# Moving the high/low split of the six early output-projection rows (attention and Fourier) from ScalarE and VectorE to GpSimd

A Trainium2 kernel in raw Bass, reviewed for correctness before it was run.

## The reference

~~~python
import math
import jax, jax.numpy as jnp
from jax import lax
import numpy as np
D_MODEL = 1024
BATCH = 1
SEQ = 128
DEPTH = 2
DEC_BATCH = 1
DEC_SEQ = 512
PAST_LEN = 128
GRID_W = 64
HEAD_DIM = 64
N_Q_HEADS = 8
N_KV_HEADS = 2
Q_PER_KV = N_Q_HEADS // N_KV_HEADS
ATTN_W = N_Q_HEADS * HEAD_DIM
KV_W = N_KV_HEADS * HEAD_DIM
WINDOW = 128
BLOCK = 128
ATTN_SCALE = 0.125
ROPE_THETA = 10000.0
NEG = -1e30
RWKV_HEADS = 4
RWKV_W = RWKV_HEADS * HEAD_DIM
DECAY_RANK = 64
ICLR_RANK = 64
GATE_RANK = 128
SHIFT_WIDTH = 3
DECAY_SCALE = 0.6065306597126334
GN_EPS = 64e-5
RWKV_IN_W = 3 * RWKV_W + GATE_RANK + 2 * DECAY_RANK + 2 * ICLR_RANK
RWKV_SPLITS = (RWKV_W, 2 * RWKV_W, 3 * RWKV_W, 3 * RWKV_W + GATE_RANK,
               3 * RWKV_W + GATE_RANK + 2 * DECAY_RANK)
FNET_GROUPS = 4
FNET_W = FNET_GROUPS * HEAD_DIM
MIX_W = ATTN_W + RWKV_W + FNET_W
IN_W = ATTN_W + 2 * KV_W + RWKV_IN_W + FNET_W
IN_SPLITS = (ATTN_W, ATTN_W + KV_W, ATTN_W + 2 * KV_W, ATTN_W + 2 * KV_W + RWKV_IN_W)
D_FF = -(-8 * D_MODEL // (3 * 256)) * 256
RMS_EPS = 1e-6
kernel_name = "hybrid_dit_gqa_rwkv7_fnet_step"
def rmsnorm(x, g):
    xf = x.astype(jnp.float32)
    y = xf * lax.rsqrt(jnp.mean(xf * xf, axis=-1, keepdims=True) + RMS_EPS)
    return (y * g.astype(jnp.float32)).astype(x.dtype)
def modulate(h, shift, scale):
    return h * (1.0 + scale) + shift
def axial_rope(x):
    T = x.shape[1]
    n_rows = T // GRID_W
    row = jnp.repeat(jnp.arange(n_rows), GRID_W)
    col = jnp.tile(jnp.arange(GRID_W), n_rows)
    half = HEAD_DIM // 2
    quarter = half // 2
    inv = ROPE_THETA ** (-jnp.arange(quarter, dtype=jnp.float32) / quarter)
    def rot(xh, pos):
        ang = pos.astype(jnp.float32)[:, None] * inv[None, :]
        cos = jnp.cos(ang)[None, :, None, :]
        sin = jnp.sin(ang)[None, :, None, :]
        x1, x2 = xh[..., :quarter], xh[..., quarter:]
        return jnp.concatenate([x1 * cos - x2 * sin, x2 * cos + x1 * sin], axis=-1)
    xf = x.astype(jnp.float32)
    out = jnp.concatenate([rot(xf[..., :half], row), rot(xf[..., half:], col)], axis=-1)
    return out.astype(x.dtype)
def softmax_with_sink(s, sink):
    sk = sink.astype(jnp.float32).reshape(N_KV_HEADS, Q_PER_KV, 1, 1)
    m = jnp.maximum(jnp.max(s, axis=-1, keepdims=True), sk)
    e = jnp.exp(s - m)
    return e / (jnp.sum(e, axis=-1, keepdims=True) + jnp.exp(sk - m))
def context_attention(q, k, v, sink):
    B, C = q.shape[:2]
    nqb = C // BLOCK
    qb = jnp.moveaxis(q.reshape(B, nqb, BLOCK, N_KV_HEADS, Q_PER_KV, HEAD_DIM), 1, 0)
    kf = k.astype(jnp.float32)
    vf = v.astype(jnp.float32)
    def one_block(qblk):
        s = jnp.einsum('bqkgd,bckd->bkgqc', qblk.astype(jnp.float32), kf) * ATTN_SCALE
        p = softmax_with_sink(s, sink)
        return jnp.einsum('bkgqc,bckd->bqkgd', p, vf)
    o = lax.map(one_block, qb)
    return jnp.moveaxis(o, 0, 1).reshape(B, C, ATTN_W).astype(q.dtype)
def latent_attention(q, k, v, k_ctx, v_ctx, sink):
    B, T = q.shape[:2]
    nb = T // BLOCK
    qb = q.reshape(B, nb, BLOCK, N_KV_HEADS, Q_PER_KV, HEAD_DIM).astype(jnp.float32)
    pad = ((0, 0), (BLOCK, BLOCK), (0, 0), (0, 0))
    kp = jnp.pad(k, pad).reshape(B, nb + 2, BLOCK, N_KV_HEADS, HEAD_DIM)
    vp = jnp.pad(v, pad).reshape(B, nb + 2, BLOCK, N_KV_HEADS, HEAD_DIM)
    kband = jnp.concatenate([kp[:, :-2], kp[:, 1:-1], kp[:, 2:]], axis=2).astype(jnp.float32)
    vband = jnp.concatenate([vp[:, :-2], vp[:, 1:-1], vp[:, 2:]], axis=2).astype(jnp.float32)
    s_lat = jnp.einsum('bnqkgd,bnskd->bnkgqs', qb, kband) * ATTN_SCALE
    s_ctx = jnp.einsum('bnqkgd,bckd->bnkgqc', qb, k_ctx.astype(jnp.float32)) * ATTN_SCALE
    qi = jnp.arange(BLOCK)[:, None]
    kj = jnp.arange(3 * BLOCK)[None, :]
    in_window = jnp.abs(kj - BLOCK - qi) <= WINDOW
    kpos = jnp.arange(nb)[:, None, None] * BLOCK - BLOCK + kj[None]
    mask = in_window[None] & (kpos >= 0) & (kpos < T)
    s_lat = jnp.where(mask[None, :, None, None], s_lat, NEG)
    p = softmax_with_sink(jnp.concatenate([s_lat, s_ctx], axis=-1), sink)
    o = (jnp.einsum('bnkgqs,bnskd->bnqkgd', p[..., :3 * BLOCK], vband)
         + jnp.einsum('bnkgqc,bckd->bnqkgd', p[..., 3 * BLOCK:], v_ctx.astype(jnp.float32)))
    return o.reshape(B, T, ATTN_W).astype(q.dtype)
def centred_shift(u, w):
    T = u.shape[1]
    half = SHIFT_WIDTH // 2
    up = jnp.pad(u, ((0, 0), (half, half), (0, 0)))
    return sum(up[:, j:j + T] * w[j] for j in range(SHIFT_WIDTH))
def rwkv_heads(t):
    return t.reshape(t.shape[:-1] + (RWKV_HEADS, HEAD_DIM))
def rwkv_scan(s0, r, w, k, v, kk, a, reverse):
    def step(S, inp):
        r_t, w_t, k_t, v_t, kk_t, a_t = inp
        S = (S * w_t[:, :, None, :]
             - jnp.einsum('bhvk,bhk->bhv', S, kk_t)[..., None] * (kk_t * a_t)[:, :, None, :]
             + v_t[..., None] * k_t[:, :, None, :])
        return S, jnp.einsum('bhvk,bhk->bhv', S, r_t)
    xs = tuple(jnp.moveaxis(t, 1, 0) for t in (r, w, k, v, kk, a))
    s_fin, ys = lax.scan(step, s0, xs, reverse=reverse)
    return s_fin, jnp.moveaxis(ys, 0, 1)
def rwkv_mix(u, s_fwd, s_bwd, p):
    B, T = u.shape[:2]
    u = centred_shift(u, p['rwkv_shift_w']).astype(jnp.float32)
    r, k, v, gd, wd, ad = jnp.split(u, RWKV_SPLITS, axis=-1)
    wd = wd.reshape(B, T, 2, DECAY_RANK)
    ad = ad.reshape(B, T, 2, ICLR_RANK)
    log_w = -DECAY_SCALE * jax.nn.sigmoid(
        p['rwkv_w0'] + jnp.einsum('btdr,drc->btdc', jnp.tanh(wd), p['rwkv_w_up']))
    a = jax.nn.sigmoid(p['rwkv_a0'] + jnp.einsum('btdr,drc->btdc', ad, p['rwkv_a_up']))
    g = jax.nn.sigmoid(gd) @ p['rwkv_g_up']
    r, k, v = rwkv_heads(r), rwkv_heads(k), rwkv_heads(v)
    kk = k * rwkv_heads(p['rwkv_k_k'])
    kk = kk * lax.rsqrt(jnp.sum(kk * kk, axis=-1, keepdims=True) + 1e-12)
    k_a = rwkv_heads(p['rwkv_k_a'])
    ys = []
    finals = []
    for d, (s0, rev) in enumerate(((s_fwd, False), (s_bwd, True))):
        a_d = rwkv_heads(a[:, :, d])
        k_d = k * (1.0 + (a_d - 1.0) * k_a)
        s_fin, y_d = rwkv_scan(s0.astype(jnp.float32), r, jnp.exp(rwkv_heads(log_w[:, :, d])),
                               k_d, v, kk, a_d, rev)
        ys.append(y_d)
        finals.append(s_fin)
    y = ys[0] + ys[1]
    mean = jnp.mean(y, axis=-1, keepdims=True)
    var = jnp.mean(jnp.square(y - mean), axis=-1, keepdims=True)
    y = ((y - mean) * lax.rsqrt(var + GN_EPS)).reshape(B, T, RWKV_W) * p['rwkv_ln_g'] + p['rwkv_ln_b']
    bonus = (jnp.sum(r * k * p['rwkv_r_k'], axis=-1, keepdims=True) * v).reshape(B, T, RWKV_W)
    return (y + bonus) * g, finals[0], finals[1]
def fourier_mix(u):
    B, T = u.shape[:2]
    z = u.astype(jnp.float32).reshape(B, T, FNET_GROUPS, HEAD_DIM)
    y = jnp.fft.fftn(z, axes=(1, 3), norm='ortho').real
    return y.reshape(B, T, FNET_W).astype(u.dtype)
def split_projection(h, w_in):
    B, T = h.shape[:2]
    q, k, v, u_rwkv, u_fnet = jnp.split(h @ w_in, IN_SPLITS, axis=-1)
    q = q.reshape(B, T, N_Q_HEADS, HEAD_DIM)
    k = k.reshape(B, T, N_KV_HEADS, HEAD_DIM)
    v = v.reshape(B, T, N_KV_HEADS, HEAD_DIM)
    return q, k, v, u_rwkv, u_fnet
def merge_and_ffn(x, o_attn, o_rwkv, o_fnet, mod, p):
    _, _, g1, sh2, sc2, g2 = mod
    o = jnp.concatenate([o_attn.astype(x.dtype), o_rwkv.astype(x.dtype), o_fnet.astype(x.dtype)],
                        axis=-1) @ p['w_out']
    x = x + g1 * o
    h = modulate(rmsnorm(x, p['norm_ffn_g']), sh2, sc2)
    gt, up = jnp.split(h @ p['ffn_w_in'], 2, axis=-1)
    return x + g2 * ((jax.nn.silu(gt) * up) @ p['ffn_w_out'])
def context_layer(x, mod_vec, p):
    mod = jnp.split(mod_vec, 6, axis=-1)
    h = modulate(rmsnorm(x, p['norm_mix_g']), mod[0], mod[1])
    q, k, v, u_r, u_f = split_projection(h, p['w_in'])
    o_attn = context_attention(q, k, v, p['attn_sink'])
    s0 = jnp.zeros((x.shape[0], RWKV_HEADS, HEAD_DIM, HEAD_DIM), jnp.float32)
    o_rwkv, s_f, s_b = rwkv_mix(u_r, s0, s0, p)
    o_fnet = fourier_mix(u_f)
    x = merge_and_ffn(x, o_attn, o_rwkv, o_fnet, mod, p)
    return x, k, v, jnp.stack([s_f, s_b], axis=1)
def latent_layer(x, mod_vec, k_ctx, v_ctx, s_ctx, p):
    mod = jnp.split(mod_vec[:, None, :], 6, axis=-1)
    h = modulate(rmsnorm(x, p['norm_mix_g']), mod[0], mod[1])
    q, k, v, u_r, u_f = split_projection(h, p['w_in'])
    o_attn = latent_attention(axial_rope(q), axial_rope(k), v, k_ctx, v_ctx, p['attn_sink'])
    o_rwkv, _, _ = rwkv_mix(u_r, s_ctx[:, 0], s_ctx[:, 1], p)
    o_fnet = fourier_mix(u_f)
    return merge_and_ffn(x, o_attn, o_rwkv, o_fnet, mod, p)
def setup_inputs(seed: int = 0) -> dict:
    key = jax.random.key(seed)
    ks = jax.random.split(key, 28)
    def n(k, shape, s):
        return s * jax.random.normal(k, shape, jnp.float32)
    L = DEPTH
    return {
        'x_prompt': n(ks[0], (BATCH, SEQ, D_MODEL), 1.0),
        'x_sample': n(ks[1], (DEC_BATCH, DEC_SEQ, D_MODEL), 1.0),
        'cache_k': n(ks[2], (DEC_BATCH, L, PAST_LEN, N_KV_HEADS, HEAD_DIM), 1.0),
        'cache_v': n(ks[3], (DEC_BATCH, L, PAST_LEN, N_KV_HEADS, HEAD_DIM), 1.0),
        'state_rwkv': n(ks[4], (DEC_BATCH, L, 2, RWKV_HEADS, HEAD_DIM, HEAD_DIM), 0.5),
        'c': n(ks[5], (DEC_BATCH, D_MODEL), 1.0),
        'c_ctx': n(ks[6], (D_MODEL,), 1.0),
        'w_ada': n(ks[7], (L, D_MODEL, 6 * D_MODEL), 0.3 * D_MODEL ** -0.5),
        'b_ada': n(ks[8], (L, 6 * D_MODEL), 0.02),
        'norm_mix_g': 1.0 + n(ks[9], (L, D_MODEL), 0.05),
        'norm_ffn_g': 1.0 + n(ks[10], (L, D_MODEL), 0.05),
        'w_in': n(ks[11], (L, D_MODEL, IN_W), D_MODEL ** -0.5),
        'w_out': n(ks[12], (L, MIX_W, D_MODEL), MIX_W ** -0.5),
        'attn_sink': n(ks[13], (L, N_Q_HEADS), 0.5),
        'rwkv_shift_w': jnp.array([0.25, 0.5, 0.25], jnp.float32)[None, :, None]
                        + n(ks[14], (L, SHIFT_WIDTH, RWKV_IN_W), 0.05),
        'rwkv_w0': jax.random.uniform(ks[15], (L, 2, RWKV_W), jnp.float32, -5.0, 1.0),
        'rwkv_w_up': n(ks[16], (L, 2, DECAY_RANK, RWKV_W), 0.1 * DECAY_RANK ** -0.5),
        'rwkv_a0': n(ks[17], (L, 2, RWKV_W), 0.5),
        'rwkv_a_up': n(ks[18], (L, 2, ICLR_RANK, RWKV_W), 0.1 * ICLR_RANK ** -0.5),
        'rwkv_g_up': n(ks[19], (L, GATE_RANK, RWKV_W), GATE_RANK ** -0.5),
        'rwkv_k_k': 0.85 + n(ks[20], (L, RWKV_W), 0.05),
        'rwkv_k_a': 1.0 + n(ks[21], (L, RWKV_W), 0.05),
        'rwkv_r_k': n(ks[22], (L, RWKV_HEADS, HEAD_DIM), 0.1),
        'rwkv_ln_g': 1.0 + n(ks[23], (L, RWKV_W), 0.05),
        'rwkv_ln_b': n(ks[24], (L, RWKV_W), 0.02),
        'ffn_w_in': n(ks[25], (L, D_MODEL, 2 * D_FF), D_MODEL ** -0.5),
        'ffn_w_out': n(ks[26], (L, D_FF, D_MODEL), D_FF ** -0.5),
        'norm_final_g': 1.0 + n(ks[27], (D_MODEL,), 0.05),
    }
def reference(x_prompt, x_sample, cache_k, cache_v, state_rwkv, c, c_ctx,
              w_ada, b_ada, norm_mix_g, norm_ffn_g, w_in, w_out, attn_sink,
              rwkv_shift_w, rwkv_w0, rwkv_w_up, rwkv_a0, rwkv_a_up, rwkv_g_up,
              rwkv_k_k, rwkv_k_a, rwkv_r_k, rwkv_ln_g, rwkv_ln_b,
              ffn_w_in, ffn_w_out, norm_final_g):
    y_p = x_prompt
    y_s = x_sample
    new_k, new_v, new_s = [], [], []
    for l in range(DEPTH):
        p = {
            'norm_mix_g': norm_mix_g[l], 'norm_ffn_g': norm_ffn_g[l],
            'w_in': w_in[l], 'w_out': w_out[l], 'attn_sink': attn_sink[l],
            'rwkv_shift_w': rwkv_shift_w[l], 'rwkv_w0': rwkv_w0[l], 'rwkv_w_up': rwkv_w_up[l],
            'rwkv_a0': rwkv_a0[l], 'rwkv_a_up': rwkv_a_up[l], 'rwkv_g_up': rwkv_g_up[l],
            'rwkv_k_k': rwkv_k_k[l], 'rwkv_k_a': rwkv_k_a[l], 'rwkv_r_k': rwkv_r_k[l],
            'rwkv_ln_g': rwkv_ln_g[l], 'rwkv_ln_b': rwkv_ln_b[l],
            'ffn_w_in': ffn_w_in[l], 'ffn_w_out': ffn_w_out[l],
        }
        mod_ctx = jax.nn.silu(c_ctx) @ w_ada[l] + b_ada[l]
        mod_lat = jax.nn.silu(c) @ w_ada[l] + b_ada[l]
        y_p, k_l, v_l, s_l = context_layer(y_p, mod_ctx, p)
        y_s = latent_layer(y_s, mod_lat, cache_k[:, l], cache_v[:, l], state_rwkv[:, l], p)
        new_k.append(k_l)
        new_v.append(v_l)
        new_s.append(s_l)
    y_prompt = rmsnorm(y_p, norm_final_g)
    y_sample = rmsnorm(y_s, norm_final_g)
    new_cache_k = jnp.stack(new_k, axis=1)
    new_cache_v = jnp.stack(new_v, axis=1)
    new_state_rwkv = jnp.stack(new_s, axis=1)
    return (y_prompt, y_sample, new_cache_k, new_cache_v, new_state_rwkv)
_drawn_inputs = setup_inputs
def setup_inputs(seed=0):
    import zlib
    import numpy as np
    out = dict(_drawn_inputs(seed))
    spreads = {}
    factors = {'cache_k': 6.656,
     'cache_v': 5.477,
     'state_rwkv': 7.99,
     'norm_ffn_g': 4.668,
     'attn_sink': 39.049,
     'rwkv_w_up': 6.491,
     'rwkv_r_k': 3.675,
     'rwkv_ln_g': 8.0,
     'rwkv_ln_b': 35.07}
    for name, (base, spread) in spreads.items():
        noise = np.random.default_rng([zlib.crc32(name.encode()), seed]).standard_normal(out[name].shape)
        drawn = base * np.exp(spread * noise) if base else spread * noise
        out[name] = __import__('jax').numpy.asarray(drawn.astype(out[name].dtype))
    for name, factor in factors.items():
        out[name] = (out[name] * factor).astype(out[name].dtype)
    return out
~~~

## The kernel before

This version passed the check below.

Parts that the change does not touch are left out, as marked.

~~~python
import math
import numpy as np
import concourse.bass as bass
from concourse import mybir
from contextlib import ExitStack
D = 1024
NC_ = 128
NL = 512
T = NL + NC_
DEPTH = 2
KT = D // 128
DFF = 2816
FT = DFF // 128
HD = 64
IN_W = 2176
CH = 64
NCH = T // CH
LCH = NL // CH
DECAY = 0.6065306597126334
GN_EPS = 64e-5
RMS_EPS = 1e-6
STREAMS = ((0, NL), (NL, T))
LEVELS = (1, 2, 4, 8, 16, 32)
S2_AT, ROPE_END = 10880, 17030
TH = T // 2
SLOTS = 4
SLOT_W = 2048
FH = FT // 2
QW = T // 4
PR_ADA, PR_NMIX, PR_NFFN, PR_SHIFT, PR_W0, PR_A0, PR_KK, PR_KA, PR_RK, PR_LNG, PR_LNB = (
    0, 48, 56, 64, 91, 95, 99, 101, 103, 105, 107)
NPR = 109
# ... lines 33 to 49 left out
CHUNKS = chunk_order()
CHUNK_AT = {c: i for i, c in enumerate(CHUNKS)}
NCHUNK = len(CHUNKS)
DMAS = {"ada": 1, "rw": 1, "q": 4, "k": 1, "v": 1, "fn": 1, "dftx": 3, "dftc": 1, "dfts": 1, "wo": 3, "f1": 2, "f2": 1}
# ... lines 54 to 59 left out
READY = ready_counts()
LAST_ITEM = {(t, 0): ("ft2", 1) for t in ("dftx", "dftc", "dfts")}
# ... lines 62 to 71 left out
UNITS = split_units()
NUNIT = len(UNITS)
UNIT_OF = {x[0]: n for n, x in enumerate(UNITS)}
NPROJ = UNIT_OF[("out", 0)]
FFN0 = UNIT_OF[("gate", 0)]
ROW_EARLY, ROW_LATE = (0, 1, 2, 3, 6, 7), (4, 5)
ROW_AT = {k: n for n, k in enumerate(ROW_EARLY + ROW_LATE)}
ROW_LO = {0: 9, 1: 10, 2: 11, 3: 12, 4: 2, 5: 3, 6: 15, 7: 16}
LAST_UNIT = {x[1]: n for n, x in enumerate(UNITS)}
# ... lines 81 to 97 left out
ATT_A = (0, 1)
ATT_B = (2, 3, 4)
ITEMS = item_order()
ITEM_AT = {x: i for i, x in enumerate(ITEMS)}
NITEM = len(ITEMS)
# ... lines 103 to 114 left out
ATT = [(b, j) for b in ATT_A + ATT_B for j in range(4)]
NATT_A = 4 * len(ATT_A)
NATT = len(ATT)
# ... lines 118 to 121 left out
GROUPS = [[(0, 0, 0), (1, 0, 1), (2, 1, 3), (3, 1, 2)],
          [(0, 0, 2), (1, 0, 3), (2, 1, 1), (3, 1, 0)],
          [(0, 0, 4), (2, 1, 4)]]
NPAIR = sum(len(g) for g in GROUPS)
# ... lines 126 to 177 left out
def build(nc, I, O):
    f32 = mybir.dt.float32
    f32r = mybir.dt.float32r
    ALU = mybir.AluOpType
    ACT = mybir.ActivationFunctionType
    AX = mybir.AxisListType
    MUL, ADD, SUB, MAX = ALU.mult, ALU.add, ALU.subtract, ALU.max
    ctx = ExitStack()
    with ctx:
        def sb(name, shape):
            return ctx.enter_context(nc.sbuf_tensor(name, shape, f32))
        signals = {}
        def sig(name, per, primed=0):
            s = Signal(ctx.enter_context(nc.semaphore(name)), per, primed)
            signals[name] = s
            return s
        def sem(name):
            return ctx.enter_context(nc.semaphore(name))
        x = sb("x", [128, KT, T])
        ring = sb("ring", [128, SLOTS, SLOT_W])
        MN = sb("MN", [128, 4, 2, 2, 64])
# ... lines 199 to 233 left out
        with nc.sbuf_tensor("h", [128, KT, T], f32) as h, nc.sbuf_tensor("mix", [128, 25736], f32) as mix:
            pass
        def sbr(name, shape):
            return ctx.enter_context(nc.sbuf_tensor(name, shape, f32r))
        with ExitStack() as part:
            def sbp(name, shape):
                return part.enter_context(nc.sbuf_tensor(name, shape, f32r))
# ... lines 241 to 264 left out
        CC = rows(12160, 2)
# ... lines 266 to 268 left out
        KK = mixv(14726, T)
        rot = mixv(15366, T)
        PB = 16006
        PW = 2272
# ... lines 273 to 275 left out
        TOK = [mix[:, b:b + 512].rearrange("p (a t) -> p a t", a=4) for b in pb]
        XY = [mix[:, b + 512:b + 768].rearrange("p (a t) -> p a t", a=4) for b in pb]
        LP = [mix[:, b + 768:b + 1280].rearrange("p (h a t) -> p h a t", h=2, a=4) for b in pb]
        P1 = [mix[:, b + 1280:b + 1408].rearrange("p (a t) -> p a t", a=2) for b in pb]
        T0 = [mix[:, b + 1408:b + 1536].rearrange("p (a t) -> p a t", a=2) for b in pb]
        UG = [mix[:, b + 1536:b + 1792].rearrange("p (h a t) -> p h a t", h=2, a=2) for b in pb]
        Qt = [mix[:, b + 1792:b + 1920].rearrange("p (c t) -> p c t", c=2) for b in pb]
        tA, tK, tB, tV = range(4)
        KA, KR, BA, BR = range(4)
# ... lines 285 to 291 left out
        Z = mix[:, PB:PB + 2560].rearrange("p (a t) -> p a t", a=5)
        RAW_W = 516
        Pm = mix[:, PB:PB + 6 * RAW_W].rearrange("p (m g t) -> p m g t", m=3, g=2)
        PT = mix[:, PB + 6 * RAW_W:PB + 6 * RAW_W + 4096].rearrange("p (m c g t) -> p m c g t", m=4, c=4, g=2)
# ... lines 296 to 312 left out
        PS = ctx.enter_context(nc.psum_tensor("PS", [128, 8, 512], f32))
# ... lines 314 to 388 left out
        def pair_index(ht, g, n):
            return ht * NPAIR + sum(len(q) for q in GROUPS[:g]) + n
        def taken(e, l, name):
            i = ITEM_AT[name]
            e.wait_ge(acc_free[i % 2].sem, acc_free[i % 2].upto(l, i // 2 + 1))
# ... lines 394 to 403 left out
        PLAN = state_plan()
        block = ctx.enter_context(nc.Block())
        @block.sync
        def _(e):
# ... lines 408 to 440 left out
            for n, (l, kind, i) in enumerate(CHUNKS):
                if (l, kind, i) == (0, "rw", 0) or (l > 0 and (kind, i) == ("rw", 2)):
                    tables_of(l)
                if (kind, i) == ("f1", 0) and l + 1 < DEPTH:
                    params(l + 1)
                if n >= SLOTS:
# ... lines 447 to 503 left out
            e.wait_ge(y_stored, 80)
        @block.gpsimd
        def _(e):
            own = Own(e, pool_own)
# ... lines 508 to 510 left out
            e.dma_start(reset[:, :], I["t_reset"]).then_inc(ld_tab, 16)
            nc.gpsimd.memset(eps[:, 0:1], RMS_EPS).then_inc(mn_zero, 1)
            nc.gpsimd.memset(eps[:, 1:2], 1e-12).then_inc(mn_zero, 1)
            nc.gpsimd.memset(eps[:, 2:3], GN_EPS).then_inc(mn_zero, 1)
            nc.gpsimd.memset(ones[:, :], 1.0).then_inc(mn_zero, 1)
            nc.gpsimd.memset(csil[:, :, :], 0.0).then_inc(mn_zero, 1)
            e.wait_ge(mn_zero, 5)
            e.wait_ge(xT_ps, 11)
            for l in range(DEPTH):
                layer_before(e, l)
                nc.gpsimd.memset(raw[:, :, 0:1], 0.0)
                nc.gpsimd.memset(raw[:, :, 513:514], 0.0)
                nc.gpsimd.memset(raw[:, :, 642:643], 0.0).then_inc(pads_zero(), 1)
                def weight_low(u):
                    n, raw_w, hi, lo = unit_weights(l, u)
                    e.wait_ge(wh_ready.sem, wh_ready.upto(l, u + 1))
                    nc.gpsimd.tensor_tensor(lo, raw_w, hi, SUB).then_inc(wl_ready(), 1)
                for u in range(UNIT_OF[("q", 2)]):
                    weight_low(u)
                e.wait_ge(ld_rope.sem, ld_rope.upto(l, 16))
                for r in range(5):
                    weight_low(UNIT_OF[("q", 2)] + r)
                    dst = qt[:, r, 0:NL] if r < 4 else kt[:, 0:NL]
                    e.wait_ge(rot_raw.sem, rot_raw.upto(l, r + 1))
                    nc.gpsimd.tensor_tensor(dst, raw[:, r % 2, 0:NL], rope[:, 0, :], MUL).then_inc(rot_cos(), 1)
                weight_low(NPROJ - 1)
                taken(e, l, ("kvT", 0))
                e.dma_start(O["new_k"][0, l].rearrange("s h d -> s (h d)"), kvout[:, :]).then_inc(kv_stored(16), 16)
                e.dma_start(O["new_v"][0, l].rearrange("s h d -> s (h d)"), vtok[:, 512:640]).then_inc(kv_stored(16), 16)
                e.wait_ge(conv_out.sem, conv_out.upto(l, 9))
                e.wait_ge(acc_ready.sem, acc_ready.upto(l, ITEM_AT[("w", 0, 0)] + 1))
                for t in range(2):
                    nc.gpsimd.tensor_scalar(rate[t], ush[:, 2 + t, :], par[:, PR_KK + t:PR_KK + t + 1], None,
                                            MUL).then_inc(kk_raw(), 1)
                for t in range(2):
                    own.after(nc.gpsimd.tensor_tensor(bon[t], ush[:, t, :], ush[:, 2 + t, :], MUL))
                    nc.gpsimd.tensor_scalar(bon[t], bon[t], par[:, PR_RK + t:PR_RK + t + 1], None,
                                            MUL).then_inc(rk_prod(), 1)
                def state_in(t):
                    e.wait_ge(s0_ps.sem, s0_ps.upto(l, 2 * t))
                    for d in range(2):
                        for g in range(2):
                            e.dma_start(s0in[0:64, d, 64 * g:64 * g + 64],
                                        I["state_rwkv"][0, l, d, 2 * t + g]).then_inc(ld_state[t](16), 16)
                def by_r_and_rate(t):
                    e.wait_ge(exps_ready.sem, exps_ready.upto(l, t + 1))
                    taken(e, l, ("kinv", t))
                    rb = ush[:, t:t + 1, :].to_broadcast([128, 2, T])
                    kb = rate[t].unsqueeze(1).to_broadcast([128, 2, T])
                    H, A_, R_, K_, B_ = row_of[t]
                    nc.gpsimd.tensor_tensor(H[:, R_:R_ + 2, :], H[:, R_:R_ + 2, :], rb, MUL)
                    nc.gpsimd.tensor_tensor(H[:, A_:A_ + 2, :], H[:, A_:A_ + 2, :], kb, MUL).then_inc(ar_done(), 1)
                state_in(0)
                by_r_and_rate(0)
                state_in(1)
                def state_out(t):
                    for d in range(2):
                        for g in range(2):
                            e.dma_start(O["new_s"][0, l, d, 2 * t + g],
                                        stout[:, d, 64 * g:64 * g + 64]).then_inc(fin_st(16), 16)
                e.wait_ge(fin_sb.sem, fin_sb.upto(l, 1))
                state_out(0)
                e.wait_ge(fin_st.sem, fin_st.upto(l, 64))
                e.wait_ge(fin_sb.sem, fin_sb.upto(l, 2))
                weight_low(NPROJ)
                weight_low(NPROJ + 1)
                state_out(1)
                for u in range(NPROJ + 2, FFN0):
                    weight_low(u)
                e.wait_ge(fin_st.sem, fin_st.upto(l, 128))
                e.wait_ge(kv_stored.sem, kv_stored.upto(l, 32))
                for u in range(FFN0, NUNIT):
                    weight_low(u)
        @block.tensor
        def _(e):
            mm = nc.tensor.matmul
            tr = nc.tensor.transpose
            e.wait_ge(ld_const, 16 * 3)
            tr(ps[6][:, 0:16], crow, ident[0:16, 0:16]).then_inc(xT_ps, 1)
            for t in range(5):
                e.wait_ge(ld_x[t], 16)
                for g in range(2):
                    n = 2 * t + g
                    if n >= 2:
                        e.wait_ge(xT_sb, n - 1)
                    for k in range(4):
                        last = tr(ps[4 + n % 2][:, 128 * k:128 * k + 128],
                                  xin[:, t, 512 * g + 128 * k:512 * g + 128 * k + 128], ident)
                    last.then_inc(xT_ps, 1)
            e.wait_ge(c_ready, 4)
            e.wait_ge(xT_sb, 10)
            def quarters(out, w, k, n, v):
                for c in range(4):
                    last = mm(out[32 * c:32 * c + 32, 0:QW], w, v[:, QW * c:QW * c + QW], start=(k == 0), stop=(k == n - 1))
# ... lines 605 to 611 left out
            for l in range(DEPTH):
# ... lines 613 to 628 left out
                def last_part(k):
                    e.wait_ge(sq_ready.sem, sq_ready.upto(DEPTH, k + 1))
                    for at, c0, step in ((0, 0, 128), (128, NL, 0)):
                        for c in range(4):
                            last = mm(ps[5][32 * c:32 * c + 32, at:at + 128], onesD[:, 0:32],
                                      sq[:, k % 2, c0 + step * c:c0 + step * c + 128],
                                      start=(k == 0 and at == 0), stop=(k == KT - 1), skip_group_check=True)
                    last.then_inc((sq_used if k < KT - 1 else nsum_ready).sem, 1)
                    if k >= 1:
# ... lines 638 to 646 left out
                def ada_half(i, la):
                    if i >= 4 and i % 2 == 0:
                        e.wait_ge(mrow_sb.sem, mrow_sb.upto(la, i // 2 - 1))
                    bank = ps[6 + i // 2 % 2]
# ... lines 651 to 668 left out
                def unit(u, order, total, first=0):
# ... lines 670 to 676 left out
                    if name[0] == "out":
                        hi, lo = row_hi, row_lo
                    w_hi, w_lo = unit_weights(l, u)[2:]
                    for n, (k, p) in enumerate(order, first):
                        if u in (0, FFN0) and p == 0:
                            e.wait_ge(h_ready.sem, h_ready.upto(l, which * KT + k + 1))
                        if u in (0, FFN0) and p == 2:
                            e.wait_ge(hl_ready.sem, hl_ready.upto(l, which * KT + k + 1))
                        if name[:2] == ("f2", 0) and p == 0:
                            e.wait_ge(hid_split.sem, hid_split.upto(l, FH * name[2] + k + 1))
                        if u == NPROJ and p == 0:
                            e.wait_ge(row_high.sem, row_high.upto(l, ROW_AT[k] + 1))
                        if u == NPROJ and p == 2:
                            e.wait_ge(row_low.sem, row_low.upto(l, ROW_AT[k] + 1))
                        w = (w_lo if p == 1 else w_hi)[:, k, :]
                        v = (lo[:, ROW_LO[k], :] if lo is row_lo else lo[:, k, :]) if p == 2 else hi[:, k, :]
                        mm(lat[:, 0:TH], w, v[:, 0:TH], start=(n == 0), stop=(n == total - 1))
                        last = mm(cx[:, 0:TH], w, v[:, TH:T], start=(n == 0), stop=(n == total - 1))
# ... lines 695 to 753 left out
                lat, cx = begin(("kvT", 0))
                taken(e, l, ("v", 0))
                for t in range(4):
                    tr(lat[:, 128 * t:128 * t + 128], KK[:, 128 * t:128 * t + 128], ident)
# ... lines 758 to 769 left out
                def ft1(t):
# ... lines 771 to 774 left out
                    last.then_inc(acc_ready(), 1)
                def ft2(f):
                    lat, cx = begin(("ft2", f))
                    if f == 0:
                        taken(e, l, ("ft1", 3))
                        taken(e, l, ("ft1", 4))
                    for t in range(4):
                        mm(lat[:, :], Z[:, t, 256 * f:256 * f + 128], tc_[:, 512 * t:512 * t + 512],
# ... lines 783 to 815 left out
                def attention(first, last_pair, items_before):
# ... lines 817 to 843 left out
                    def values(m):
                        b, j = ATT[m]
                        bank = ps[6 + m % 2]
                        if m >= 2:
                            e.wait_ge(o_sb.sem, o_sb.upto(l, m - 1))
                        e.wait_ge(pt_sb.sem, pt_sb.upto(l, 2 * m + 2))
                        tiles = key_tiles(b)
# ... lines 851 to 874 left out
                def recurrence(ht, items_before, pairs_before):
                    for q_ in range(2):
                        e.wait_ge(acc_free[q_].sem, acc_free[q_].upto(l, (items_before + 1 - q_) // 2))
                    e.wait_ge(o_sb.sem, o_sb.upto(l, pairs_before))
                    e.wait_ge(scaled_ready.sem, scaled_ready.upto(l, ht + 1))
                    e.wait_ge(ar_done.sem, ar_done.upto(l, ht + 1))
# ... lines 881 to 884 left out
                    for g, group in enumerate(GROUPS):
                        base = pair_index(ht, g, 0)
                        H, A_, R_, K_, B_ = row_of[ht]
# ... lines 888 to 1068 left out
        def _(e):
# ... lines 1070 to 1098 left out
            for l in range(DEPTH):
# ... lines 1100 to 1109 left out
                act(par[:, :], lat[:, 0:NPR], ACT.Copy).then_inc(free(), 1)
                taken(e, l, ("small", 0))
                act(omka[:, :], par[:, PR_KA:PR_KA + 2], ACT.Copy, scale=-1.0, bias=1.0).then_inc(par_ready(), 1)
                def weight_high(u):
# ... lines 1114 to 1187 left out
                def ft2_copy(f):
                    free, lat, cx = ready(("ft2", f))
                    act(uf[:, f, 0:NL], lat[:, :], ACT.Copy)
                    act(uf[:, f, NL:T], cx[:, 0:128], ACT.Copy).then_inc(free(), 1)
# ... lines 1192 to 1225 left out
                def attention(first, last_pair, t):
# ... lines 1227 to 1236 left out
                        nt = len(key_tiles(b))
                        if m >= 4:
                            e.wait_ge(pv_done.sem, pv_done.upto(l, m - 3))
                        for g in range(2):
                            e.wait_ge(pt_ps.sem, pt_ps.upto(l, 2 * m + g + 1))
                            act(PT[:, m % 4, 0:nt, g, :], ps[4 + g][:, 0:128 * nt].rearrange("p (c t) -> p c t", c=nt),
                                ACT.Copy).then_inc(pt_sb(), 1)
                    for m in range(first, last_pair + 1):
                        if t is not None and 3 <= m - first < 6:
                            prep_exp(t, m - first - 3)
                        if m < last_pair:
                            pexp(m)
                        if first <= m - 1 < last_pair:
                            ptcopy(m - 1)
                attention(0, NATT_A, 1)
                def row_split(k):
                    act(row_hi[:, k, :], row_of_out[k], ACT.Copy).then_inc(row_high(), 1)
                def recurrence(ht):
                    for d in range(2):
                        e.wait_ge(s0_ps.sem, s0_ps.upto(l, 2 * ht + 2))
                        ck = 0 if d == 0 else LCH - 1
                        act(St[:, d, 0, :], ps[7][:, 64 * d:64 * d + 64], ACT.Copy,
                            scale=emid[:, ht, d, ck:ck + 1]).then_inc(s0_sb(), 1)
                    for g, group in enumerate(GROUPS):
                        base = pair_index(ht, g, 0)
                        ng = len(group)
                        for n, (p, d, t) in enumerate(group):
                            e.wait_ge(tok_ps.sem, tok_ps.upto(l, base + n + 1))
                            act(TOK[p].rearrange("p (b a) t -> p b (a t)", b=2), PS[:, 2 * p:2 * p + 2, 256:512],
                                ACT.Copy).then_inc(tok_sb(), 1)
                        if ht == 1 and g == 0:
                            e.wait_ge(o_sb.sem, o_sb.upto(l, NATT))
                            row_split(ROW_EARLY[0])
                            row_split(ROW_EARLY[1])
                        for lv in range(6):
                            for n, (p, d, t) in enumerate(group):
                                e.wait_ge(xy_ps.sem, xy_ps.upto(l, 6 * base + lv * ng + n + 1))
                                act(XY[p].rearrange("p a t -> p (a t)"), ps[2 * p + 1][:, 0:256],
                                    ACT.Copy).then_inc(xy_sb(), 1)
                        for n, (p, d, t) in enumerate(group):
                            e.wait_ge(ug_ps.sem, ug_ps.upto(l, base + n + 1))
                            act(UG[p].rearrange("p h a t -> p (h a t)"), ps[2 * p][:, 0:256],
                                ACT.Copy).then_inc(ug_sb(), 1)
                        if ht == 1 and g < 2:
                            if g == 1:
                                taken(e, l, ("ft2", 0))
                                taken(e, l, ("ft2", 1))
                            row_split(ROW_EARLY[2 + 2 * g])
                            row_split(ROW_EARLY[3 + 2 * g])
                    e.wait_ge(fin_ps.sem, fin_ps.upto(l, ht + 1))
                    if ht == 1:
                        e.wait_ge(fin_st.sem, fin_st.upto(l, 64))
                    act(stout, ps[6][0:64, 0:256].rearrange("p (a t) -> p a t", a=2), ACT.Copy).then_inc(fin_sb(), 1)
                recurrence(0)
                attention(NATT_A, NATT, None)
                recurrence(1)
                weight_high(NPROJ)
                weight_high(NPROJ + 1)
                for t in range(2):
                    taken(e, l, ("mean", t))
                    act(e01[:, t, :], ush[:, 2 + t, :], ACT.Square).then_inc(ysq_ready(), 1)
                for t in range(2):
                    free, lat, cx = ready(("var", t))
                    act(e01[:, t, 0:QW], lat[:, 0:QW], ACT.Sqrt, bias=eps[:, 2:3]).then_inc(free(), 1)
                ahead = l + 1 if l + 1 < DEPTH else None
                if ahead:
                    ada_rows(0, ahead)
                    ada_rows(1, ahead)
                for t in range(2):
                    taken(e, l, ("g", t))
                    row_split(4 + t)
                for k in range(KT):
                    if k + 2 < KT:
                        weight_high(NPROJ + k + 2)
                    taken(e, l, ("out", k))
                    norm_square(l, 1, k)
                e.wait_ge(fin_st.sem, fin_st.upto(l, 128))
                norm_root(l, 1)
                if ahead:
# ... lines 1316 to 1322 left out
                for u in range(FFN0 + 2, NUNIT + 2):
# ... lines 1324 to 1326 left out
                    if name[0] == "gate":
# ... lines 1328 to 1333 left out
                        act(tmp[:, TH:T], cx[:, 0:TH], ACT.Sigmoid).then_inc(hid_sig(), 1)
                    if name[0] == "f2" and name[2] == 1:
                        taken(e, l, name)
                        norm_square(l + 1, 0, name[1])
            e.wait_ge(nsum_ready.sem, nsum_ready.upto(DEPTH, 1))
# ... lines 1339 to 1344 left out
        def _(e):
            own = Own(e, dve_own)
            V = nc.vector
# ... lines 1348 to 1377 left out
            def low_part(l, which, k):
                hi, lo = (h_hi, h_lo) if which else (in_hi, in_lo)
                e.wait_ge(h_ready.sem, h_ready.upto(l, which * KT + k + 1))
                for s, (a, b) in enumerate(STREAMS):
                    last = V.scalar_tensor_tensor(lo[:, k, a:b], h[:, k, a:b], mod[:, 24 * which + k, s:s + 1],
                                                  hi[:, k, a:b], ADD, SUB)
                last.then_inc(hl_ready(), 1)
            e.wait_ge(xT_sb, 10)
            for l in range(DEPTH):
# ... lines 1387 to 1403 left out
                for m in range(9):
                    taken(e, l, ("rw", m))
                    wl = par[:, PR_SHIFT + m:PR_SHIFT + m + 1]
                    wr = par[:, PR_SHIFT + 18 + m:PR_SHIFT + 19 + m]
# ... lines 1408 to 1414 left out
                for r in range(5):
# ... lines 1416 to 1418 left out
                    V.tensor_tensor(rot[:, 0:NL], lat[:, :], rope[:, 1, :], MUL).then_inc(free(), 1)
                    taken(e, l, ("swap", r))
                    e.wait_ge(rot_cos.sem, rot_cos.upto(l, r + 1))
                    V.tensor_tensor(dst, dst, rot[:, 0:NL], ADD).then_inc(rot_done(), 1)
# ... lines 1423 to 1428 left out
                def prep(t, step):
# ... lines 1430 to 1432 left out
                    H, A_, R_, K_, B_ = row_of[t]
                    a_, k_ = (h[:, 6:8, :], CC) if t == 0 else (a1, h1[:, 6:8, :])
                    if step == 0:
                        taken(e, l, ("w", t, 0))
                        taken(e, l, ("w", t, 1))
                        V.tensor_tensor_scan(CC[:, 0, :], reset[:, :], S2[:, 0, :], 0.0, MUL, ADD)
                        own.after(V.tensor_tensor_scan(CC[:, 1, :], reset[:, :], S2[:, 1, :], 0.0, MUL, ADD))
                    elif step == 1:
                        V.tensor_copy(end[:, 0, :].unsqueeze(2), c0[:, :, 63:64])
                        V.tensor_copy(mid[:, 0, :].unsqueeze(2), c0[:, :, 31:32])
                        own.after(V.tensor_copy(end[:, 1, :].unsqueeze(2), c1[:, :, 63:64]))
                        own.after(V.tensor_tensor(CC[:, 1, :], S2[:, 1, :], CC[:, 1, :], SUB))
                    elif step == 2:
                        own.after(V.tensor_tensor(c1, c1, end[:, 1, :].unsqueeze(2).to_broadcast([128, NCH, CH]), ADD))
                        own.after(V.tensor_copy(mid[:, 1, :].unsqueeze(2), c1[:, :, 32:33]))
                    elif step == 3:
                        own.after(V.tensor_tensor(chunks(CC), chunks(CC),
                                                  mid[:, :, :].rearrange("p a c -> p (a c)").unsqueeze(2).to_broadcast(
                                                      [128, 2 * NCH, CH]), SUB))
                    elif step == 4:
                        own.after(V.tensor_tensor(end[:, :, :], end[:, :, :], mid[:, :, :], SUB))
                        V.tensor_tensor(S2, CC, S2, SUB).then_inc(cum_ready(), 1)
                    elif step == 5:
                        e.wait_ge(exps_ready.sem, exps_ready.upto(l, t + 1))
# ... lines 1457 to 1480 left out
                def rate_inverse(t):
                    taken(e, l, ("kk", t))
                    V.reciprocal(rate_sq[t][:, 0:QW], rate_sq[t][:, 0:QW]).then_inc(kk_inv(), 1)
                def rate_scale(t):
# ... lines 1485 to 1487 left out
                def bonus(t):
                    taken(e, l, ("bonus", t))
                    if t == 0:
                        e.wait_ge(ar_done.sem, ar_done.upto(l, 1))
# ... lines 1492 to 1497 left out
                rate_scale(1)
                taken(e, l, ("kinv", 0))
                taken(e, l, ("kinv", 1))
                for step in range(5, 11):
                    prep(0, step)
# ... lines 1503 to 1506 left out
                def attention(first, last_pair, t):
# ... lines 1508 to 1528 left out
                    def normalise(m):
# ... lines 1530 to 1532 left out
                        if m >= 2:
                            e.wait_ge(o_sb.sem, o_sb.upto(l, m - 1))
                        own.after(V.tensor_copy(inv_row[:, m % 2, :], bank[:, 128:256]))
                        V.tensor_tensor(qt[:, j, 128 * b:128 * b + 128], bank[:, 0:128], inv_row[:, m % 2, :], MUL).then_inc(o_sb(), 1)
                    between = [(), (3,), (4,)]
                    for m in range(first, last_pair + 3):
# ... lines 1539 to 1542 left out
                        if first <= m - 1 < last_pair:
                            inverse(m - 1)
                        for step in between[m - first] if t is not None and m - first < len(between) else ():
                            prep(t, step)
                e.wait_ge(ld_par.sem, ld_par.upto(l, ld_par.per))
                V.tensor_scalar(nsink[:, :], sink[:, :], -1.0, None, MUL).then_inc(nsink_ready(), 1)
                e.wait_ge(nsink_ready.sem, nsink_ready.upto(l, 1))
                attention(0, NATT_A, 1)
                def row_lower(k):
                    e.wait_ge(row_high.sem, row_high.upto(l, ROW_AT[k] + 1))
                    V.tensor_tensor(row_lo[:, ROW_LO[k], :], row_of_out[k], row_hi[:, k, :],
                                    SUB).then_inc(row_low(), 1)
                nchain = [0]
                def recurrence(ht):
                    for g, group in enumerate(GROUPS):
                        base = pair_index(ht, g, 0)
                        ng = len(group)
                        if ht == 0 and g == 0:
                            prep(1, 5)
                            prep(1, 6)
                        for n, (p, d, t) in enumerate(group):
                            e.wait_ge(prod_ps.sem, prod_ps.upto(l, base + n + 1))
                            V.tensor_tensor(P1[p], PS[:, 2 * p:2 * p + 2, 256:320],
                                            lvl[:, d, 0:1, :].to_broadcast([128, 2, 64]), MUL).then_inc(l0_sb(), 1)
                            V.tensor_tensor(LP[p].rearrange("p h (a b) t -> p h a (b t)", a=2),
                                            PS[:, 2 * p:2 * p + 2, 0:256].rearrange("p h (a t) -> p h a t", a=2),
                                            masks[:, d, :].unsqueeze(1).unsqueeze(1).to_broadcast([128, 2, 2, 128]),
                                            MUL).then_inc(lp_sb(), 1)
                            e.wait_ge(l0_sb.sem, l0_sb.upto(l, base + n + 1))
                            V.tensor_tensor(T0[p], P1[p], eye64[:, :].unsqueeze(1).to_broadcast([128, 2, 64]),
                                            ADD).then_inc(t0_sb(), 1)
                        if ht == 0:
                            prep(1, 7 + 2 * g)
                        else:
                            row_lower(ROW_EARLY[2 * g])
                        for lv in range(1, 6):
                            at = 5 * base + (lv - 1) * ng
                            for n, (p, d, t) in enumerate(group):
                                e.wait_ge(p1_ps.sem, p1_ps.upto(l, at + n + 1))
                                V.tensor_tensor(P1[p], ps[2 * p][:, 0:128].rearrange("p (a t) -> p a t", a=2),
                                                lvl[:, d, lv:lv + 1, :].to_broadcast([128, 2, 64]), MUL).then_inc(
                                                    p1_sb(), 1)
                        if ht == 0:
                            prep(1, 8 + 2 * g)
                        else:
                            row_lower(ROW_EARLY[2 * g + 1])
                        for n, (p, d, t) in enumerate(group):
                            e.wait_ge(qmn_ps.sem, qmn_ps.upto(l, base + n + 1))
                            c = slice(128 * t, 128 * t + 128)
                            two = PS[:, 2 * p:2 * p + 2, :]
                            V.tensor_tensor(MN[:, p, 0, :, :], two[:, :, 0:64],
                                            eye64[:, :].unsqueeze(1).to_broadcast([128, 2, 64]), ADD)
                            V.tensor_tensor(Qt[p], two[:, :, 64:128],
                                            row_of[ht][0][:, 2 + d, c].rearrange("p (c t) -> p c t", c=2), ADD)
                            V.tensor_tensor(MN[:, p, 1, :, :], two[:, :, 128:192],
                                            dec[:, ht, d, 2 * t:2 * t + 2].unsqueeze(2).to_broadcast([128, 2, 64]),
                                            MUL).then_inc(qmn_sb(), 1)
                        order = y_order(group)
                        steps = chain_steps(group)
                        nseen = 0
                        for i, (p, d, t, hf, ck) in enumerate(steps):
                            if needs_state(ck, d):
                                slot, need = PLAN[(ht, g, d, ck)]
                                e.wait_ge(st_ps.sem, st_ps.upto(l, nchain[0] + 1))
                                e.wait_ge(qmn_sb.sem, qmn_sb.upto(l, base + len(group)))
                                V.scalar_tensor_tensor(St[:, d, 1 - slot, :], ps[2 * p + 1 - hf][:, 256:320],
                                                       dec[:, ht, d, ck:ck + 1], MN[:, p, 1, hf, :], MUL,
                                                       ADD).then_inc(st_sb(), 1)
                                nchain[0] += 1
                            if p in [s_[0] for s_ in steps[i + 1:]]:
                                continue
                            n, (p, d, t) = nseen, order[nseen]
                            nseen += 1
                            e.wait_ge(y_ps.sem, y_ps.upto(l, base + n + 1))
                            c = slice(128 * t, 128 * t + 128)
                            yc = ush[:, 2 + ht, c].rearrange("p (c t) -> p c t", c=2)
# ... lines 1619 to 1627 left out
                recurrence(0)
                attention(NATT_A, NATT, None)
                recurrence(1)
                e.wait_ge(y_sb.sem, y_sb.upto(l, y_sb.per))
                for t in range(2):
                    free, lat, cx = ready(("mean", t))
                    y = ush[:, 2 + t, :]
                    V.tensor_tensor(y[:, 0:NL], y[:, 0:NL], lat[:, :], SUB)
                    V.tensor_tensor(y[:, NL:T], y[:, NL:T], cx[:, 0:NC_], SUB).then_inc(free(), 1)
                for t in range(2):
                    y = ush[:, 2 + t, :]
                    taken(e, l, ("var", t))
                    V.reciprocal(e01[:, t, 0:QW], e01[:, t, 0:QW]).then_inc(var_inv(), 1)
                for t in range(2):
# ... lines 1642 to 1644 left out
                    V.tensor_tensor(y[:, NL:T], y[:, NL:T], cx[:, 0:NC_], MUL).then_inc(free(), 1)
                    taken(e, l, ("vinv", t))
                    own.after(V.tensor_scalar(y, y, par[:, PR_LNG + t:PR_LNG + t + 1], par[:, PR_LNB + t:PR_LNB + t + 1],
                                              MUL, ADD))
# ... lines 1649 to 1654 left out
                for t in range(2):
                    row_lower(4 + t)
                def turned(k):
                    e.wait_ge(ld_grow, 16)
# ... lines 1659 to 1675 left out
                for hf in range(2):
                    for i in range(FH * hf, FH * hf + FH):
# ... lines 1678 to 1680 left out
                        V.tensor_tensor(tmp[:, TH:T], tmp[:, TH:T], gcx[:, 0:TH], MUL).then_inc(gfree(), 1)
                        taken(e, l, ("gate", i))
                        free, lat, cx = ready(("up", i))
                        V.tensor_tensor(tmp[:, 0:TH], tmp[:, 0:TH], lat[:, 0:TH], MUL)
                        V.tensor_tensor(tmp[:, TH:T], tmp[:, TH:T], cx[:, 0:TH], MUL).then_inc(free(), 1)
                        taken(e, l, ("up", i))
                        own.after(V.tensor_copy(hid_hi[:, i % FH, :], tmp[:, :]))
                        V.tensor_tensor(hid_lo[:, i % FH, :], tmp[:, :], hid_hi[:, i % FH, :], SUB).then_inc(hid_split(), 1)
                    for m in range(KT):
                        residual(("f2", m, hf), m, 40, TH)
                        if l == DEPTH - 1 and hf == 1 and m > 0:
                            turned(m - 1)
                if l == DEPTH - 1:
# ... lines 1694 to 1702 left out
INS = ["x_prompt", "x_sample", "cache_k", "cache_v", "state_rwkv", "c", "c_ctx", "w_ada", "b_ada", "norm_mix_g",
# ... lines 1704 to 1706 left out
OUTS = [("y_p", (1, NC_, D)), ("y_s", (1, NL, D)), ("new_k", (1, DEPTH, NC_, 2, HD)),
# ... lines 1708 to 1762 left out
def kernel(**inputs):
# ... lines 1764 to 1769 left out
    for name, a in named:
        arrays["in_" + name] = a
        I[name] = nc.dram_tensor("in_" + name, a.shape, f32, kind="ExternalInput").ap()
    for name, shape in OUTS:
        O[name] = nc.dram_tensor("out_" + name, shape, f32, kind="ExternalOutput").ap()
# ... lines 1775 to 1778 left out
~~~

## The change

The output projection multiplies f32r high and low parts of eight row tiles. Six of these tiles, the four attention rows and the two Fourier rows, are final before the second recurrence ends. The change takes their rounding copy off ScalarE and their residual subtraction off VectorE, both of which sat inside `recurrence(1)`. GpSimd, which would otherwise wait for `fin_sb`, now does both, so the recurrence's chain on the other two engines gets shorter. Rows 4 and 5 stay where they were.

~~~diff
--- before.py
+++ after.py
@@ -570,8 +570,19 @@
                                         stout[:, d, 64 * g:64 * g + 64]).then_inc(fin_st(16), 16)
                 e.wait_ge(fin_sb.sem, fin_sb.upto(l, 1))
                 state_out(0)
                 e.wait_ge(fin_st.sem, fin_st.upto(l, 64))
+                def row_split(k):
+                    n = ROW_AT[k]
+                    nc.gpsimd.tensor_copy(row_hi[:, k, :], row_of_out[k]).then_inc(row_high(), 1)
+                    e.wait_ge(row_high.sem, row_high.upto(l, n + 1))
+                    nc.gpsimd.tensor_tensor(row_lo[:, ROW_LO[k], :], row_of_out[k], row_hi[:, k, :],
+                                            SUB).then_inc(row_low(), 1)
+                e.wait_ge(o_sb.sem, o_sb.upto(l, NATT))
+                taken(e, l, ("ft2", 0))
+                taken(e, l, ("ft2", 1))
+                for k in ROW_EARLY:
+                    row_split(k)
                 e.wait_ge(fin_sb.sem, fin_sb.upto(l, 2))
                 weight_low(NPROJ)
                 weight_low(NPROJ + 1)
                 state_out(1)
@@ -1263,12 +1274,8 @@
                         for n, (p, d, t) in enumerate(group):
                             e.wait_ge(tok_ps.sem, tok_ps.upto(l, base + n + 1))
                             act(TOK[p].rearrange("p (b a) t -> p b (a t)", b=2), PS[:, 2 * p:2 * p + 2, 256:512],
                                 ACT.Copy).then_inc(tok_sb(), 1)
-                        if ht == 1 and g == 0:
-                            e.wait_ge(o_sb.sem, o_sb.upto(l, NATT))
-                            row_split(ROW_EARLY[0])
-                            row_split(ROW_EARLY[1])
                         for lv in range(6):
                             for n, (p, d, t) in enumerate(group):
                                 e.wait_ge(xy_ps.sem, xy_ps.upto(l, 6 * base + lv * ng + n + 1))
                                 act(XY[p].rearrange("p a t -> p (a t)"), ps[2 * p + 1][:, 0:256],
@@ -1276,14 +1283,8 @@
                         for n, (p, d, t) in enumerate(group):
                             e.wait_ge(ug_ps.sem, ug_ps.upto(l, base + n + 1))
                             act(UG[p].rearrange("p h a t -> p (h a t)"), ps[2 * p][:, 0:256],
                                 ACT.Copy).then_inc(ug_sb(), 1)
-                        if ht == 1 and g < 2:
-                            if g == 1:
-                                taken(e, l, ("ft2", 0))
-                                taken(e, l, ("ft2", 1))
-                            row_split(ROW_EARLY[2 + 2 * g])
-                            row_split(ROW_EARLY[3 + 2 * g])
                     e.wait_ge(fin_ps.sem, fin_ps.upto(l, ht + 1))
                     if ht == 1:
                         e.wait_ge(fin_st.sem, fin_st.upto(l, 64))
                     act(stout, ps[6][0:64, 0:256].rearrange("p (a t) -> p a t", a=2), ACT.Copy).then_inc(fin_sb(), 1)
@@ -1572,10 +1573,8 @@
                             V.tensor_tensor(T0[p], P1[p], eye64[:, :].unsqueeze(1).to_broadcast([128, 2, 64]),
                                             ADD).then_inc(t0_sb(), 1)
                         if ht == 0:
                             prep(1, 7 + 2 * g)
-                        else:
-                            row_lower(ROW_EARLY[2 * g])
                         for lv in range(1, 6):
                             at = 5 * base + (lv - 1) * ng
                             for n, (p, d, t) in enumerate(group):
                                 e.wait_ge(p1_ps.sem, p1_ps.upto(l, at + n + 1))
@@ -1583,10 +1582,8 @@
                                                 lvl[:, d, lv:lv + 1, :].to_broadcast([128, 2, 64]), MUL).then_inc(
                                                     p1_sb(), 1)
                         if ht == 0:
                             prep(1, 8 + 2 * g)
-                        else:
-                            row_lower(ROW_EARLY[2 * g + 1])
                         for n, (p, d, t) in enumerate(group):
                             e.wait_ge(qmn_ps.sem, qmn_ps.upto(l, base + n + 1))
                             c = slice(128 * t, 128 * t + 128)
                             two = PS[:, 2 * p:2 * p + 2, :]
~~~

## The check

The check is the build for the chip, then a run in the instruction-level simulator with its race detector on. The run must end, and the outputs must be finite and agree with the reference within bounds. The ways it can end:

A. it passes
B. a data race: two accesses to the same memory (SBUF, PSUM or DRAM) that nothing orders, a PSUM bank conflict among them
C. a semaphore race: a wait that different increments can meet, or an increment or clear that is not ordered with a wait and can change what the wait sees
D. deadlock or hang: instructions wait on each other for ever, whether the build finds the cycle, the simulator stops, or the run times out
E. NaN or inf turns up in an output or on the way
F. wrong values: finite, but they differ from the reference by more than the check allows
G. a read of memory that was never written or still holds another tile's data, or an access out of bounds
H. the build refuses the kernel: no space, an operand or instruction that the hardware rules do not allow, or a check of the builder such as low-precision accumulation
I. the chip stops the program with an error

## The review, before the run

**Semaphores `row_high` and `row_low` (least trusted).** The totals hold. Each layer still gives eight increments of each, six from GpSimd in the order 0, 1, 2, 3, 6, 7, then two for rows 4 and 5. `ROW_AT` gives 0 to 5 for the early rows and 6 and 7 for the late ones.

Before the change, `row_high` had one producer (ScalarE) and `row_low` had one (VectorE). Program order therefore made "count at least n+1" mean "row n is done". Now each has two producers, so something must order GpSimd's sixth increment before the seventh.

- ScalarE reaches `row_split(4 + t)` through `taken(e, l, ("g", t))`. That chain runs through `recurrence(1)`, mean, var, vinv and g, on TensorE, VectorE and ScalarE.
- The latest GpSimd signal visible on that path late in the layer is `fin_st.upto(l, 64)`. It comes from `state_out(0)`, which precedes the new loop.
- `fin_st.upto(l, 128)` is waited on only after `row_split(4 + t)`.
- `wl_ready` of `NPROJ`, `row_high` and `row_low` are consumed by TensorE in unit `NPROJ`. With two alternating accumulators, ("out", 0) cannot be held open across both g items, so it should not precede ("g", 0). That gives ScalarE no edge from GpSimd.

So these interleavings are not excluded:

- GpSimd's own `e.wait_ge(row_high.sem, row_high.upto(l, n + 1))` at n = 5 needs 6. Five GpSimd increments plus ScalarE's row 4 also make 6, and the subtraction could then read an unfinished `row_hi[:, 7, :]`.
- Five GpSimd `row_low` increments plus VectorE's row 4 can also make 6. VectorE's wait for `row_high` at 7 proves at most that all six copies ran. It does not prove that GpSimd's last subtraction ran.

By time this should not occur. Six copies and six subtractions of 640 columns come to perhaps 12 to 15 µs at the rates in the Trainium skill's "GPSIMD Engine Reference", while three recurrence groups should take much longer. The values should therefore be right. A detector that follows ordering edges, not timing, can still object. The rest of the kernel avoids this pattern: `ld_state[t]` and `ld_x[t]` are split per `t`, and `acc_free` is chained through TensorE.

**Source rows.** Rows 0 to 3 are the attention results that VectorE writes into `qt`. GpSimd waits for `o_sb.upto(l, NATT)`, with NATT = 20, so every block of every row is written and the q reads on TensorE are past. Rows 6 and 7 are `uf`; the two `taken(e, l, ("ft2", f))` waits cover ScalarE's copies. Safe.

**Destination `row_hi`.** It probably lies over `h`, whose readers belong to `recurrence(0)`. TensorE's and VectorE's work there precedes attention B, and `o_sb` at NATT comes after both. The old code also overwrote this memory before the later groups of `recurrence(1)`, so those groups cannot need it. Starting somewhat earlier looks safe.

**Destination `row_lo`.** The indices 9 to 12, 15 and 16 look like the source rows themselves, so the subtraction is in place, as it was on VectorE. The wait between copy and subtraction is present.

**Deadlock.** GpSimd's new waits are on attention B and ft2, neither of which needs later GpSimd work. It formerly waited for `fin_sb` at 2, which is later still. ScalarE's `fin_st` wait at 64 is fed before the new loop. Safe.

**Operands and numerics.** All operands are in SBUF, so GpSimd is allowed. `weight_low` already writes low parts by a GpSimd SUB. The copy into the f32r view should round as VectorE's `tensor_copy` into `hid_hi` does. The same formulas apply, so drift is unlikely.

**Layer reuse.** TensorE consumes all eight rows before the next layer overwrites the regions; that order is unchanged. Layer 1's base of 8 is reached before its first early row.

**Scope.** ScalarE's `row_split` and VectorE's `row_lower` remain defined for rows 4 and 5. The GpSimd helper uses names that other engine bodies already share.

Everything but the shared counters closes.

A 0.36, B 0.06, C 0.51, D 0.01, E 0.01, F 0.02, G 0.01, H 0.02, I 0.00

Forecast: C

## The result

The version failed with a semaphore race.

~~~text
SemaphoreRace: Activation (I-18886) increments semaphore 120:row_high from 6 to 7 and is not ordered after Pool (I-616)'s wait for it >= 1, which can be met by Pool (I-614) (incremented it to 1) and also by this update: on hardware the wait may pass after either.
~~~

## The repair

A later version passed the same check. Against the failing version:

~~~diff
--- before.py
+++ after.py
@@ -1299,18 +1299,20 @@
                 for t in range(2):
                     free, lat, cx = ready(("var", t))
                     act(e01[:, t, 0:QW], lat[:, 0:QW], ACT.Sqrt, bias=eps[:, 2:3]).then_inc(free(), 1)
                 ahead = l + 1 if l + 1 < DEPTH else None
                 if ahead:
                     ada_rows(0, ahead)
                     ada_rows(1, ahead)
                 for t in range(2):
                     taken(e, l, ("g", t))
+                    if t == 0:
+                        e.wait_ge(row_low.sem, row_low.upto(l, len(ROW_EARLY)))
                     row_split(4 + t)
                 for k in range(KT):
                     if k + 2 < KT:
                         weight_high(NPROJ + k + 2)
                     taken(e, l, ("out", k))
                     norm_square(l, 1, k)
                 e.wait_ge(fin_st.sem, fin_st.upto(l, 128))
                 norm_root(l, 1)
                 if ahead:
~~~

## Why

**The fault.** The change gives the shared counters `row_high` and `row_low` two producers each, and nothing orders the last increment of the first producer before the first increment of the second.

In the version before, ScalarE made all eight `row_high` increments and VectorE all eight `row_low` increments. Program order on one engine then made a count of n+1 in layer 0 mean that the row with `ROW_AT` n was done.

After the change, GpSimd makes six increments of each counter in each layer, meant to be the first six, through `for k in ROW_EARLY:` and its `row_split(k)`. ScalarE still increments `row_high` for rows 4 and 5, at `row_split(4 + t)`. VectorE still increments `row_low` for them, at `row_lower(4 + t)`.

**How the message arises.** In layer 0, `ROW_EARLY[0]` is row 0, so n = 0. The copy increments `row_high` to 1, and `e.wait_ge(row_high.sem, row_high.upto(l, n + 1))` waits for at least 1. The message names exactly this pair, with Pool I-614 as the increment and Pool I-616 as the wait.

The other increment it names is an Activation one from 6 to 7. Six is the number of GpSimd rows, so the seventh in layer 0 is ScalarE's row 4. In the run GpSimd's copies were ahead: the count already stood at 6. The race detector asks for an ordering edge, and none leads from Pool's wait to ScalarE's `row_split(4)`.

- ScalarE's gate there is `taken(e, l, ("g", t))`.
- The GpSimd signal it waits for earlier in the late part of the layer, `fin_st.upto(l, 64)`, comes from `state_out(0)`, which GpSimd issues before the new loop.
- Its wait for `fin_st.upto(l, 128)` comes after `row_split(4 + t)`.

If GpSimd were late, ScalarE's increments could fill the count in place of GpSimd's own. For n = 5, five GpSimd copies plus row 4 would also make 6.

**The repair.** It adds one condition and one wait: `if t == 0:` and `e.wait_ge(row_low.sem, row_low.upto(l, len(ROW_EARLY)))`, before ScalarE's first late split. `len(ROW_EARLY)` is 6.

- GpSimd's sixth `row_low` increment follows, in its program order, all six copies and all six waits on `row_high`. ScalarE's increments to 7 and 8 are therefore ordered after every one of them.
- The new wait cannot itself be met by the wrong producer. VectorE's `row_lower(4)` first waits for `row_high` at 7. ScalarE's contribution to that count now comes only after its wait on `row_low` at 6, so the first six `row_low` increments are GpSimd's.
- The same edge closes the twin gap on `row_low`, where nothing ordered VectorE's increment for row 4 after GpSimd's sixth.
- `t == 0` is enough, because `row_split(5)` follows on the same engine.
- The wait closes no cycle. GpSimd's loop needs `o_sb`, the two ft2 items and its own copies, none of which come after ScalarE's late splits.

The repair cures the fault: it creates the missing order. It contains no other changed line, and the later version passed the same check.

**Not settled.** The tool message names one conflict. That the same gap exists on `row_low` follows from the code; whether the tool would have flagged it was not shown. A wait on `row_high` at 6 in place of `row_low` would not order GpSimd's last subtraction before VectorE's increment. That alternative is not run.

## On a chip

The tool states that on hardware the wait may pass after either increment, and the code contains no edge that forbids it. Harm needs GpSimd to lag behind the whole of `recurrence(1)` and the normalisation after it; GpSimd's subtraction could then read an unfinished `row_hi` row, with no error. In the simulated run GpSimd's six copies had come first (the count went from 6 to 7), and no chip run is shown.

## The review in hindsight

The review was right about both the cause and the letter. The deciding step was "Now each has two producers, so something must order GpSimd's sixth increment before the seventh", followed by the search along ScalarE's path. That search found that `fin_st.upto(l, 64)` comes from before the new loop and that `fin_st.upto(l, 128)` is waited on too late.

It then separated ordering from timing: it judged the values likely right and still expected a detector that follows edges to object. The run bears out the second half, with the count going from 6 to 7 in the expected sequence and the race reported all the same.

Its worked example used the wait at n = 5, where one stray increment is enough. The tool reported the first wait, for at least 1. The same missing edge leaves all six waits open, so this is a difference of example and not a flaw in the argument.

It also named the `row_low` half, which the repair's choice of semaphore closes along with `row_high`.

## What to carry to other kernels

When work moves to another engine but keeps its semaphore, list every engine that increments that counter after the move. If there are two, and a wait takes only part of the total, find the edge that puts the increments it does not count after those it counts or after the wait itself. A large margin in time is no such edge, and the race detector reported the pair here even though the count it printed was the intended one. One wait by the second producer on the first producer's last signal can close it, as long as that signal cannot itself be met by someone else.
